# A change to a kernel

A Trainium2 kernel in raw Bass. Each change is traced through the code before it is run; then its result is given, and at the end why.

## The inputs

From the reference program:

~~~python
D_MODEL = 1024
BATCH = 1
SEQ = 1024
DEPTH = 1
HEAD_DIM = 64
ATTN_HEADS_PER_GROUP = 8
DILATED_GROUPS = ((128, 1), (512, 4), (2048, 16))
N_GROUPS = 3
ATTN_WIDTH = ATTN_HEADS_PER_GROUP * HEAD_DIM
N_ATTN_HEADS = N_GROUPS * ATTN_HEADS_PER_GROUP
QBLOCK = 128
N_BUCKETS = 32
MAX_DISTANCE = 2048
RWKV_HEADS = 8
RWKV_HEAD_SIZE = 64
RWKV_WIDTH = RWKV_HEADS * RWKV_HEAD_SIZE
DECAY_LORA = 64
AAA_LORA = 64
GN_EPS = 64e-5
RMS_EPS = 1e-6
QKV_COLS = 3 * N_GROUPS * ATTN_WIDTH
OFF_ATTN_GATE = QKV_COLS
OFF_RWKV = OFF_ATTN_GATE + ATTN_WIDTH
RWKV_SHIFT_COLS = 3 * RWKV_WIDTH + DECAY_LORA + AAA_LORA
OFF_RWKV_GATE = OFF_RWKV + RWKV_SHIFT_COLS
OFF_MERGE = OFF_RWKV_GATE + RWKV_WIDTH
IN_COLS = OFF_MERGE + 2 * D_MODEL
DEPTH_2 = 2
N_A_LAYERS = DEPTH_2 // 2
N_B_LAYERS = DEPTH_2 - N_A_LAYERS
CHUNK = 128
A_WIDTH = 2 * D_MODEL
A_GROUPS = 8
A_GROUP_CH = A_WIDTH // A_GROUPS
N_Q_HEADS = D_MODEL // HEAD_DIM
N_KV_HEADS = 4
Q_PER_KV = N_Q_HEADS // N_KV_HEADS
def setup_inputs(seed=0):
    out = dict(first_inputs(seed))
    for name, value in second_inputs(seed + 1).items():
        if name != "x":
            out[name + "_2"] = value
    return out
def setup_inputs(seed=0):
    import zlib
    import numpy as np
    out = dict(_drawn_inputs(seed))
    spreads = {}
    factors = {'rwkv_ln_b': 5.25, 'a_ln_g_2': 2.926, 'a_ln_b_2': 6.997}
    for name, (base, spread) in spreads.items():
        noise = np.random.default_rng([zlib.crc32(name.encode()), seed]).standard_normal(out[name].shape)
        drawn = base * np.exp(spread * noise) if base else spread * noise
        out[name] = __import__('jax').numpy.asarray(drawn.astype(out[name].dtype))
    for name, factor in factors.items():
        out[name] = (out[name] * factor).astype(out[name].dtype)
    return out
~~~

## The kernel

This version passes the check below. Parts that the changes do not touch are left out, as marked.

~~~python
from contextlib import ExitStack
import math
import numpy as np
import concourse.bass as bass
from concourse import mybir
F32 = mybir.dt.float32
F32R = mybir.dt.float32r
ALU = mybir.AluOpType
ACT = mybir.ActivationFunctionType
P = 128
T = 1024
D = 1024
HALF = 512
KT = D // P
PAIRS = 4
# ... lines 16 to 19 left out
NCH = T // C
# ... lines 21 to 27 left out
EPS = 1e-6
# ... lines 29 to 34 left out
    ident = np.eye(P)
    blocks = (r[:, None] // C == r[None, :] // C)
    ones = np.ones((P, P))
# ... lines 38 to 79 left out
def build(nc, d, out):
    ctx = ExitStack()
    with ctx:
        base = (nc.sbuf_base + 255) // 256 * 256
        def at(name, kb, shape, dt=F32):
            n = int(np.prod(shape[1:])) * 4
            assert kb * KB + n <= 207 * KB + 512, (name, kb, n)
            return nc.alloc_sbuf_tensor_at(name, list(shape), dt, offset=base + int(kb * KB))
        def sem(name):
            return ctx.enter_context(nc.semaphore(name))
        G = [nc.alloc_psum_tensor(f"gemm{h}", [P, HALF], F32) for h in range(2)]
        S2 = nc.alloc_psum_tensor("scores", [P, 2 * HALF], F32)
        PT2 = nc.alloc_psum_tensor("probs_t", [P, 2 * HALF], F32)
        PV = nc.alloc_psum_tensor("weighted", [P, HALF], F32)
        MB = nc.alloc_psum_tensor("max_rows", [P, HALF], F32)
# ... lines 95 to 100 left out
        ident = cst[:, 0:128]
        blocks = cst[:, 128:256]
        ones = cst[:, 256:384]
# ... lines 104 to 111 left out
        gain = {n: prm[:, 8 * i:8 * i + 8] for i, n in enumerate(
            ("pre_norm_gain", "post_norm_gain", "a_pre_g_2", "a_post_g_2", "kv_norm_g_2", "b_pre_g_2", "b_post_g_2"))}
# ... lines 114 to 173 left out
        xt2 = at("x_again", 128, [P, KT, T])
        nsq = at("norm_squares", 192, [P, T])
# ... lines 176 to 181 stand in the diff
        vg_first = [at(f"mlp_vg_first{b}", 178 + 8 * b, [P, HALF]) for b in range(2)]
        vln = at("mlp_v", 128, [P, 8, AW])
# ... lines 184 to 190 left out
        sg = at("mlp_s", 196, [P, T])
        vg = at("mlp_vg", 124, [P, T])
# ... lines 193 to 204 stand in the diff
        pr2 = at("prob2", 76, [P, 2, 4, 256])
        pts2 = at("prob2_t", 84, [P, 4, 256])
        scaled_s = at("scaled_product2", 92, [P, 2, HALF])
# ... lines 208 to 211 left out
        x3_stage, ident_r = at("x3_stage", 204, [P, HALF]), at("ident_r", 206, [P, P], F32R)
# ... lines 213 to 219 left out
        x2_d = nc.dram_tensor("x2_scratch", (P, KT, T), F32).ap()
# ... lines 221 to 223 left out
        def unit(name, w, rows, col, nk=KT):
# ... lines 225 to 251 left out
        U_O = len(units)
        for j in range(KT):
            unit("wo", d["w_out"][0], 0, j * P)
        U_V = len(units)
# ... lines 256 to 262 left out
        U_AO = len(units)
# ... lines 264 to 266 left out
        U_KV = len(units)
# ... lines 268 to 270 left out
        U_QZ = len(units)
# ... lines 272 to 274 left out
        U_BO = len(units)
        for ch in range(2):
# ... lines 277 to 289 left out
        LOW_AFTER = {U_QZ + 5: (0,), U_QZ + 7: (1,), U_QZ + 10: (2,), U_QZ + 12: (3,), U_QZ + 15: (4,), U_QZ + 16: (5,), U_QZ + 17: (6, 7)}
        O_FIRST, O_SECOND = (4, 5, 6, 7), (6, 7, 4, 5)
# ... lines 292 to 305 stand in the diff
                slot_before[u] = last_in[u % 2]
                last_in[u % 2] = u
# ... lines 308 to 313 left out
        SQ_BASE = 28
# ... lines 315 to 317 left out
        ADD_BASE = 21
        ADDS = KT - 2
        sq_add = {U_O + 3: [(SQ_OUT, None, 1)], U_O + 4: [(SQ_OUT, None, 2)], U_O + 6: [(SQ_OUT, None, 3)],
                  U_O + 7: [(SQ_OUT, 0, 4), (SQ_OUT, 0, 5), (SQ_OUT, 0, 6)], U_V: [(SQ_OUT, 1, 6)],
                  U_V + 1: [(SQ_X2, 0, 1), (SQ_OUT, 1, 7), (SQ_X2, 0, 2), (SQ_X2, 0, 3), (SQ_OUT, 1, 4), (SQ_X2, 0, 4), (SQ_X2, 0, 5), (SQ_X2, 0, 6)],
                  U_V + 3: [(SQ_X2, 1, k) for k in range(1, 7)]}
# ... lines 324 to 331 stand in the diff
            counts.update({"in": SIDE_IN, "norm": SIDE_NORM, "bonus": SIDE_BONUS if p else SIDE_BONUS + 4})
            counts.update({f"amat{f}": SIDE_AMAT[f] for f in range(4)})
# ... lines 334 to 336 left out
            first = sorted(range(3 * NCH), key=lambda i: (i % 3 == 0, i))
# ... lines 338 to 354 left out
        def bank_of(u, h):
            return run_no[u, h] % 2
# ... lines 357 to 361 left out
        den_slots = {20 * p + (28 if p < LAST else 26): p for p in range(PAIRS)}
        weight_slots = {20 * p + (29 if p < LAST else 26): p for p in range(PAIRS)}
# ... lines 364 to 369 stand in the diff
            first = n == 0 if g == 0 else (n % 2 == 0 if g == 1 else True)
            return (1,) if first else (0, 1)
# ... lines 372 to 391 left out
        def E(name):
# ... lines 393 to 399 stand in the diff
        g_evac = [E("gemm_evac0"), E("gemm_evac1")]
        bias_in = [E("bias_in0"), E("bias_in1")]
# ... lines 402 to 407 stand in the diff
            last = max(run_no[u, h] for h in range(2)) if u < U_BO else 2 * u + 1
            eng.wait_ge(g_full[last % 2], last // 2 + 1)
        def weight_part(u, low, ks):
            n = ks.stop - ks.start
            if u == U_END - 1:
# ... lines 413 to 418 stand in the diff
            else:
                c0 = 1024 + P * ks.start
                row = wx_v[:, 2 * w_extra[u] + low, c0:c0 + P * n]
            return row.rearrange("p (k c) -> p k c", c=P)
        def weight_tile(u, low, k):
            return weight_part(u, low, slice(k, k + 1))[:, 0, :]
        @block.sync
        def _(sp):
# ... lines 427 to 430 left out
            for u in range(2, U_END):
                name, src, nk = units[u]
                sp.wait_ge(E("w_split"), u - 1)
                dst = raw[:, u % 2, 0:nk, :]
                if u >= U_BO:
                    dst = raw[:, u % 2].rearrange("p k c -> p (k c)").rearrange("p (k n) -> p k n", k=2)
                sp.dma_start(dst, src).then_inc(w_raw[u % 2], 16)
# ... lines 438 to 447 left out
        def _(pool):
            Q = Own(pool, E("pool_chain"))
            def parts(n, size):
                return [slice(i, min(i + size, n)) for i in range(0, n, size)]
            for u in range(U_END):
                nk, s = units[u][2], u % 2
                pool.wait_ge(w_raw[s], 16 * (u // 2 + 1))
                if U_KV <= u < U_BO:
                    g = gain["kv_norm_g_2" if u < U_QZ else "b_pre_g_2"]
                    pool.wait_ge(E("prm_in"), 32)
                    for ks in parts(KT, 2):
                        Q(pool.tensor_tensor(raw[:, s, ks, :], raw[:, s, ks, :], g[:, ks].unsqueeze(2).to_broadcast([P, 2, P]), ALU.mult))
                if u in (U_O + 4, U_O + 5):
# ... lines 461 to 466 stand in the diff
                    Q(pool.tensor_copy(weight_part(u, 0, ks), raw[:, s, ks, :]))
                for ks in parts(nk, 2):
                    Q(pool.tensor_tensor(weight_part(u, 1, ks), raw[:, s, ks, :], weight_part(u, 0, ks).bitcast(F32), ALU.subtract), E("w_split") if ks.stop == nk else None)
                for i in LOW_AFTER.get(u, ()):
# ... lines 471 to 481 stand in the diff
                    for ts in parts(n, 256):
                        cs = slice(first + ts.start, first + ts.stop)
                        Q(pool.tensor_tensor(sq_buf[0][:, cs], sq_buf[0][:, cs], sq_buf[1][:, cs], ALU.add), E("sq_added") if ts.stop == n else None)
                for k in y2_add.get(u, ()):
                    pool.wait_ge(E("sq"), SQ_BASE + k + 1)
                    for ts in parts(T, 256):
                        Q(pool.tensor_tensor(sq_buf[0][:, ts], sq_buf[0][:, ts], sq_buf[1][:, ts], ALU.add), E("sq_added") if ts.stop == T else None)
                for p in range(PAIRS - 1):
                    i = u - 2 - (U_SIDE[p + 1] - 4)
                    if 0 <= i < 3:
                        for h in range(2):
                            pool.wait_ge(*emptied(u - 2, h))
# ... lines 494 to 496 left out
        def _(pe):
            def gemm_step(u, h, k, hi, lo, start=True, stop_=True):
                nk, b = units[u][2], bank_of(u, h)
                if k == 0:
# ... lines 501 to 512 stand in the diff
                for k in range(units[u][2]):
                    if ready:
                        ready(k, h)
                    gemm_step(u, h, k, hi, lo, start, stop_)
            def moving(hi, lo):
                return (lambda k, h: hi[:, k, HALF * h:HALF * h + HALF]), (lambda k, h: lo[:, k, HALF * h:HALF * h + HALF])
# ... lines 519 to 528 left out
            def v_rows(gi):
                u = 10 * (gi // 3) + 3 * (gi % 3) + 2
                for h in range(2):
                    pe.wait_ge(*emptied(u, h))
# ... lines 533 to 538 left out
            def scores(c):
                p, g, t = quads[c]
                gi = 3 * p + g
                for h in range(2):
                    pe.wait_ge(*emptied(10 * p + 3 * g + 1, h))
# ... lines 544 to 552 left out
            def transposes(c):
# ... lines 554 to 557 left out
                pe.wait_ge(E("v_rows"), 2 * (3 * p + g) + 2)
# ... lines 559 to 590 left out
            def spread_weight(p, b):
                th, g = b // 3, b % 3
                pe.wait_ge(E("w_low"), p + 1)
                if 6 * p + b > 0:
                    pe.wait_ge(E("blended"), 6 * p + b)
                pe.matmul(MB[:], pick[:, th * P:th * P + P], weight[p][:, g, :], start=True, stop=True).then_inc(E("w_spread"), 1)
# ... lines 597 to 773 left out
            for j in range(KT):
                for i, src in enumerate((OA, OR)):
# ... lines 776 to 804 stand in the diff
                    gemm_half(U_O + j, h, *MG, ready=(lambda k, h: pe.wait_ge(E("low_part"), PART["m"] + k + 1)) if j == 0 and h == 0 else None)
# ... lines 806 to 815 left out
            def h2_ready(k, h):
                pe.wait_ge(E("low_part"), PART["h2"] + KT * h + k + 1)
            def v_rows_of(g):
                pe.wait_ge(E("scaled_used"), 2 * g + 2)
                if 2 * g > 0:
                    pe.wait_ge(E("vln_rows"), 2 * g)
                for t in range(2):
                    src = vg_first[t][:] if g < 4 else vg[:, halves[t]]
# ... lines 824 to 868 left out
            def y_ready(k0):
                return lambda k, h: pe.wait_ge(E("low_part"), PART["y"] + k0 + k + 1)
            for j in range(KT):
                for kh in range(2):
                    u = U_AO + 2 * j + kh
# ... lines 874 to 905 stand in the diff
                for x, hh, ti in pairwise:
                    n = 2 * t + ti
# ... lines 908 to 912 left out
            def transposes2(c):
# ... lines 914 to 916 left out
                for x, hh, ti in quad:
                    for b in key_blocks2(2 * t + ti):
                        m = pe.transpose(PT2[:, x * 256 + b * P:x * 256 + b * P + P], pr2[:, c % 2, x, b * P:b * P + P], ident)
# ... lines 920 to 925 stand in the diff
                    n = 2 * t + ti
# ... lines 927 to 944 stand in the diff
                if 0 <= c - 2 < 4 * QP:
# ... lines 946 to 950 left out
                if s in x3_slot:
# ... lines 952 to 957 stand in the diff
                for kk in range(2):
                    k, ws = 2 * kp + kk, slice(4 * kk, 4 * kk + 4)
# ... lines 960 to 964 left out
                    first = m0 if kk == 0 else first
                return first, m
            def bank_free(n):
# ... lines 968 to 975 left out
                else:
                    pe.wait_ge(g_evac[n - 6], outs_at_end)
            for ch in range(2):
                for kps in ((0,), (1,), (2,), (3,)) if ch == 0 else ((0,), (1,), (2, 3)):
                    for kp in kps:
                        pe.wait_ge(E("w_split"), U_BO + 4 * ch + kp + 1)
                        pe.wait_ge(E("xn_low"), KT + 2 * kp + 2)
                    for n in range(8):
                        if kps[0] == 0:
                            if ch == 0:
                                bank_free(n)
                            else:
                                pe.wait_ge(E("bo_mul"), n + 1)
                        for kp in kps:
                            first, m = out_part(n, U_BO + 4 * ch + kp)
                        if ch == 1 and kps[0] == 0 and n == 0:
                            first.then_inc(w_used, 1)
# ... lines 993 to 997 left out
        def _(dve):
# ... lines 999 to 1029 left out
                    V(v.tensor_copy(vrows[:, gi % 2, 4 * t:4 * t + 4, :], PT2[:, HALF * t:HALF * t + HALF].rearrange("p (n c) -> p n c", n=4)), E("v_rows"))
# ... lines 1031 to 1065 left out
            def weight_low(p):
                dve.wait_ge(E("w_high"), p + 1)
                V(v.tensor_tensor(weight[p][64:98], rw_max[:], weight[p][0:34].bitcast(F32), ALU.subtract), E("w_low"))
# ... lines 1069 to 1078 left out
            def mixed_in(i):
                dst = (lora[:], *raw_of)[i]
                for h in range(2):
                    dve.wait_ge(*emptied(U_R + i, h))
# ... lines 1083 to 1134 left out
                V(v.tensor_tensor(olo[:, k, :], oF[:, k, :] if k >= 4 else oA[k][:], ohi[:, k, :].bitcast(F32), ALU.subtract), E("low_part"))
# ... lines 1136 to 1263 left out
            def merged_low(j):
                dve.wait_ge(E("high_part"), PART["m"] + j + 1)
                V(v.scalar_tensor_tensor(mlo[:, j, 0, :], gates[:, 2 * j + 1, :], 0.5, mhi[:, j, :].bitcast(F32), ALU.mult, ALU.subtract), E("low_part"))
            for j in range(KT):
                u = U_M + 2 * j
                dve.wait_ge(E(f"load_{j // 2}"), 32)
                for i in range(2):
                    for h in range(2):
                        cs = slice(HALF * h, HALF * h + HALF)
                        wait_full(dve, u + i, h)
                        V(v.scalar_tensor_tensor(gates[:, 2 * j + i, cs], gates[:, 2 * j + i, cs], 1.0, G[h][:], ALU.add, ALU.mult), emptied(u + i, h))
                V(v.tensor_tensor(gates[:, 2 * j + 1, :], gates[:, 2 * j, :], gates[:, 2 * j + 1, :], ALU.add), E("merged"))
                if j:
# ... lines 1277 to 1288 stand in the diff
                dve.wait_ge(E("rstd_full"), norms[0])
            def rstd_in_sbuf(n):
                dve.wait_ge(E("nrs"), n)
            half_n = [0]
            def scaled(u, h, dst):
                n = half_n[0]
                half_n[0] += 1
                wait_full(dve, u, h)
                if n - 1 > 0:
                    dve.wait_ge(E("scaled_used"), n - 1)
                V(v.tensor_tensor(dst, G[bank_of(u, h)][:], nrs[:, HALF * h:HALF * h + HALF], ALU.mult), emptied(u, h))
            g_, g2 = gain["post_norm_gain"], gain["a_pre_g_2"]
            def x2_tile(h, k):
                cs = slice(HALF * h, HALF * h + HALF)
                V(v.scalar_tensor_tensor(y1[:, k, cs], y1[:, k, cs], g_[:, k:k + 1], S2[:, cs], ALU.mult, ALU.mult))
                V(v.tensor_tensor(y1[:, k, cs], y1[:, k, cs], xt2[:, k, cs], ALU.add), E("x2"))
            def h2_low(h, k):
                cs = slice(HALF * h, HALF * h + HALF)
                dve.wait_ge(E("high_part"), PART["h2"] + KT * h + k + 1)
                V(v.scalar_tensor_tensor(h2lo[:, k, cs], y1[:, k, cs], g2[:, k:k + 1], h2hi[:, k, cs].bitcast(F32), ALU.mult, ALU.subtract), E("low_part"))
# ... lines 1309 to 1324 left out
            def gate_z(i):
# ... lines 1326 to 1328 left out
                for h in range(2):
                    dve.wait_ge(E("scaled_used"), 32 + 4 * i + 3 + h)
# ... lines 1331 to 1379 left out
            for i in range(16):
# ... lines 1381 to 1390 left out
                dve.wait_ge(E("scaled_used"), 32 + 4 * i + 2)
# ... lines 1392 to 1394 left out
            for i in range(16):
# ... lines 1396 to 1423 stand in the diff
                dve.wait_ge(E("exp_done"), len(quads) + c)
                for x, hh, ti in quad:
                    lo = P if 2 * t + ti == 0 else 0
                    col = c % 2 * 4 + x
# ... lines 1428 to 1443 left out
            def gated2(c):
                i, t = c // 4, c % 4
                dve.wait_ge(E("pv_full"), len(quads) + c + 1)
                cs = slice(256 * t, 256 * t + 256)
# ... lines 1448 to 1450 left out
            for s in range(S_SLOTS + 1):
# ... lines 1452 to 1457 left out
                for is_z, i, u, h in ends_in.get(s - 1, ()):
                    if is_z:
                        dve.wait_ge(E("scaled_used"), 100 + 2 * i + h + 1)
# ... lines 1461 to 1471 left out
                for is_z, i, u, h in ends_in.get(s, ()):
                    if is_z:
                        scaled(u, h, scaled_s[:, h, :])
                    else:
                        cs = slice(HALF * h, HALF * h + HALF)
# ... lines 1477 to 1479 left out
            acc = (MB[:], S2[:, 0:HALF], S2[:, HALF:], PT2[:, 0:HALF], PT2[:, HALF:], PV[:], G[0][:], G[1][:])
# ... lines 1481 to 1485 left out
            for n in range(8):
                var = row_var[:, n:n + 1]
# ... lines 1488 to 1494 stand in the diff
        @block.scalar
        def _(act):
            A = Own(act, E("act_chain"))
            a = nc.scalar
            act.dma_start(ident, d["shape_consts"][:, 0:128]).then_inc(E("ident_in"), 16)
# ... lines 1500 to 1722 left out
            for k in range(3, 8):
                if k - 3 > 0:
                    act.wait_ge(E("pair_done"), k - 3)
                if k >= 6:
                    act.wait_ge(E("low_part"), PART["o"] + 3 * (k - 6) + 1)
# ... lines 1728 to 1731 left out
            act.wait_ge(w_used, U_O)
# ... lines 1733 to 1735 left out
            def root(n0=0, n1=8, copied=None):
                roots[0] += 1
                act.wait_ge(E("norm_var"), roots[0])
                A(a.activation(stat[:, 344 + n0:344 + n1], stat[:, 344 + n0:344 + n1], ACT.Sqrt), E("norm_sd"))
                if copied:
                    act.wait_ge(E("rstd_full"), roots[0])
                    cs = slice(copied[0] * P, copied[1] * P)
                    A(a.activation(nrs[:, cs], S2[:, cs], ACT.Copy), E("nrs"))
            def square_part(src, k, cs, first, added):
                if added:
                    act.wait_ge(E("sq_added"), added)
                A(a.activation(sq_buf[0 if first else 1][:, cs], src[:, k, cs], ACT.Square), E("sq"))
            def out_half(j, h):
                wait_full(act, U_O + j, h)
# ... lines 1750 to 1752 left out
            def x2_part(h, k):
                cs = slice(HALF * h, HALF * h + HALF)
                act.wait_ge(E("x2"), KT * h + k + 1)
                act.dma_start(x2_d[:, k, cs], y1[:, k, cs]).then_inc(E("x2_out"), 16)
                A(a.activation(h2hi[:, k, cs], y1[:, k, cs], ACT.Copy, scale=g2[:, k:k + 1]), E("high_part"))
                if k == 0:
                    act.wait_ge(E("sq_used"), 1 if h == 0 else 2)
# ... lines 1760 to 1774 left out
            def v_gelu(g, b):
# ... lines 1776 to 1778 left out
                act.wait_ge(*emptied(U_V + i, h))
                src, dst = (scaled_first[b][:], vg_first[b][:]) if g < 4 else (scaled_g[:, b, :], vg[:, HALF * b:HALF * b + HALF])
# ... lines 1781 to 1791 left out
            act.wait_ge(E("low_part"), PART["h2"] + 2 * KT)
            act.dma_start(wsr[:], d["a_w_s_2"][0].rearrange("g t s -> t g s")).then_inc(E("ws_in"), 16)
            act.dma_start(bsb[:], d["a_b_s_2"][0:1].to_broadcast([P, 8, P])).then_inc(E("ws_in"), 16)
# ... lines 1795 to 1813 stand in the diff
                for h in range(2):
                    act.wait_ge(*emptied(U_UZ + 2 * i, h))
# ... lines 1816 to 1825 left out
                for h in range(2):
                    act.wait_ge(*emptied(U_UZ + 2 * i + 1, h))
                    A(a.activation(zg[:, HALF * h:HALF * h + HALF], scaled_g[:, h, :], ACT.Tanh, scale=0.5), E("scaled_used"))
            act.wait_ge(w_used, U_AO)
            for i in range(16):
# ... lines 1831 to 1859 stand in the diff
                src = PT2[:].rearrange("p (n k) -> p n k", n=4)
# ... lines 1861 to 1863 left out
            def exps2(c):
# ... lines 1865 to 1867 left out
                for x, hh, ti in quad:
                    lo = P if 2 * t + ti == 0 else 0
                    col = c % 2 * 4 + x
# ... lines 1871 to 1878 left out
            def residual_rows(j):
                n, ch = j // 2, j % 2
# ... lines 1881 to 1884 left out
                act.dma_start(x3_d[n * P:(n + 1) * P, HALF * ch:HALF * ch + HALF], x3_stage[:]).then_inc(E("x3_out"), 16)
            for s in range(S_SLOTS + 1):
# ... lines 1887 to 1894 left out
                for is_z, i, u, h in ends_in.get(s, ()):
                    if is_z:
                        act.wait_ge(*emptied(u, h))
# ... lines 1898 to 1902 left out
            acc = (MB[:], S2[:, 0:HALF], S2[:, HALF:], PT2[:, 0:HALF], PT2[:, HALF:], PV[:], G[0][:], G[1][:])
            act.wait_ge(w_used, U_BO)
            act.wait_ge(E("x3_out"), 16 * 16)
            act.dma_start(gain_row[:], d["b_post_g_2"].to_broadcast([P, D])).then_inc(E("prm_in"), 16)
# ... lines 1907 to 1909 left out
            for n in range(8):
                act.wait_ge(E("bo_full"), n + 1)
                A(a.activation(sq_junk[:], acc[n], ACT.Square, accum_out=row_sq[:, n:n + 1]), E("squares"))
# ... lines 1913 to 1919 stand in the diff
_INS = ["x", "w_in", "rwkv_w_up", "rwkv_a_up", "w_up_attn", "w_up_rwkv", "w_out", "a_w_in_2", "a_w_s_2", "a_b_s_2", "a_w_out_2",
# ... lines 1921 to 1940 left out
~~~

## The check

Each version is built for the chip and then run in the instruction-level simulator with its race detector on. The run must end, and the outputs must be finite and agree with the reference within bounds. A version can fail by a data race, a semaphore race, a deadlock, NaN or inf, wrong values, a read of memory that it has not written, or a refusal by the build. The simulator fills memory that was never written with NaN and refuses most reads of bytes that still belong to an earlier tile.

## Change 1, to the kernel above

~~~diff
--- before.py
+++ after.py
@@ -176,6 +176,7 @@
         nsum = at("norm_sum", 196, [P, T])
         nrs = at("norm_rstd", 200, [P, T])
         sq_buf = (nsq, nsum)
+        x3_square = (nsum[:, HALF:T], nsum[:, 0:HALF])
         h2hi, h2lo = at("h2_hi", 32, [P, KT, T], F32R), at("h2_lo", 64, [P, KT, T], F32R)
         wx_o, wx_v = at("w_extra_out", 32, [P, 8, 2048], F32R), at("w_extra_v", 160, [P, 4, 2048], F32R)
         scaled_first = [at(f"scaled_first{b}", 162 + 8 * b, [P, HALF]) for b in range(2)]
@@ -193,12 +194,14 @@
         scaled_g = at("scaled_product", 120, [P, 2, HALF])
         yhi, ylo = at("mlp_y_hi", 32, [P, 16, T], F32R), at("mlp_y_lo", 128, [P, 8, AW], F32R)
         y2 = at("block2a_out", 96, [P, KT, T])
-        res = at("residual", 32, [P, KT, T])
-        xnhi, xnlo = at("xn_hi", 128, [P, KT, T], F32R), at("xn_lo", 160, [P, KT, T], F32R)
+        res = [at(f"residual{h}", 48 + 16 * h, [P, KT, HALF]) for h in range(2)]
+        xnhi = [at(f"xn_hi{h}", 128 + 32 * h, [P, KT, HALF], F32R) for h in range(2)]
+        xnlo = [at(f"xn_lo{h}", 144 + 32 * h, [P, KT, HALF], F32R) for h in range(2)]
+        wx_k = at("w_extra_kv", 32, [P, 2, 2, KT, P], F32R)
         kd = at("k_dup", 96, [P, 4, T])
-        vt2 = at("v_rows", 112, [P, 8, 256])
+        v_pairs = at("v_rows", 112, [P, 2, 2, 2, 256])
         q2 = at("q2_t", 120, [P, 2, T])
-        v2T = at("v2_t", 192, [P, T])
+        v2T = [[at(f"v2_t{j}{h}", 124 - 4 * j + 2 * h, [P, HALF]) for h in range(2)] for j in range(2)]
         ys = at("swa_y", 32, [P, QP, T])
         zs2 = at("z2_silu", 64, [P, 2, T])
         neg2 = at("neg_logits2", 72, [P, 4, 256])
@@ -292,14 +295,17 @@
         halves_run = [(0, 0), (1, 0), (0, 1), (1, 1)] + [(u, h) for u in range(2, U_O + 4) for h in range(2)]
         halves_run += [(U_O + j, 0) for j in O_FIRST] + [(U_O + j, 1) for j in O_SECOND]
         halves_run += [(U_V + i, h) for h in range(2) for i in range(4)]
-        halves_run += [(u, h) for u in range(U_V + 4, U_BO) for h in range(2)]
+        halves_run += [(u, h) for u in range(U_V + 4, U_KV) for h in range(2)]
+        halves_run += [(U_KV + j, h) for h in range(2) for j in range(4)]
+        halves_run += [(u, h) for u in range(U_QZ, U_BO) for h in range(2)]
         run_no = {uh: n for n, uh in enumerate(halves_run)}
         out_no, outs = {}, [0, 0]
         for n, (u, h) in enumerate(halves_run):
             out_no[u, h] = outs[n % 2]
             outs[n % 2] += not (U_AO <= u < U_KV and (u - U_AO) % 2 == 0)
         outs_at_end = outs[0]
-        w_extra = {U_O + 4: 0, U_O + 5: 1, U_V + 2: 0, U_V + 3: 1}
+        w_extra = {U_O + 4: 0, U_O + 5: 1, U_V + 2: 0, U_V + 3: 1, U_KV + 1: 0, U_KV + 2: 1}
+        in_max_rows = ((U_KV + 2, 0), (U_KV + 2, 1))
         slot_before, last_in = {}, [None, None]
         for u in range(U_END):
             if u not in w_extra:
@@ -324,8 +330,9 @@
         y2_add = {}
         for k in range(1, KT - 1):
             y2_add.setdefault(U_AO + 2 * k + 3, []).append(k)
-        HALF_STEPS = 3
         SUMS_AT_Y2 = 4
+        SQ_X3 = SQ_BASE + KT + 1
+        ADD_X3 = ADD_BASE + ADDS
         def side_plan(p):
             total = 16 * (U_SIDE[p + 1] - U_SIDE[p])
             counts = {f"pre{f}": SIDE_PRE[f] * (p > 0) for f in range(4)}
@@ -364,6 +371,8 @@
         low_slots = {20 * p + (30 if p < LAST else 27): p for p in range(PAIRS)}
         blend_slots = {20 * p + 31 + b: (p, b) for p in range(LAST) for b in range(6)}
         oa_slots = {20 * p + 38: p for p in range(LAST)}
+        def v_block(n):
+            return v_pairs[:, n % 4 // 2, n // 4, n % 2, :]
         def stat_bank(p, j):
             return (MB[:], S2[:, 0:HALF], S2[:, HALF:], MB[:])[j] if p == LAST else MB[:]
         def key_blocks(g, n):
@@ -393,7 +402,7 @@
             if name not in made:
                 made[name] = sem(name)
             return made[name]
-        PART = {"o": 0, "m": 8, "h2": 16, "y": 32, "xn": 48, "ys": 56}
+        PART = {"o": 0, "m": 8, "h2": 16, "y": 32, "xn": 48, "ys": 64}
         w_raw = [E("w_raw0"), E("w_raw1")]
         g_full = [E("gemm_full0"), E("w_used")]
         w_used = g_full[1]
@@ -402,6 +411,8 @@
         block = ctx.enter_context(nc.Block())
         def emptied(u, h):
             return g_evac[bank_of(u, h)], out_no[u, h] + 1
+        def product(u, h):
+            return MB if (u, h) in in_max_rows else G[bank_of(u, h)]
         def wait_full(eng, u, h):
             eng.wait_ge(g_full[bank_of(u, h)], run_no[u, h] // 2 + 1)
         def wait_used(eng, u):
@@ -413,6 +424,8 @@
                 return (wlo_x if low else whi_x)[:, ks, :]
             if u not in w_extra:
                 return (wlo if low else whi)[:, u % 2, ks, :]
+            if u >= U_KV:
+                return wx_k[:, w_extra[u], low, ks, :]
             if u < U_V:
                 c0 = 1536 + P * (ks.start % 4)
                 row = wx_o[:, 4 * w_extra[u] + 2 * low + ks.start // 4, c0:c0 + P * n]
@@ -461,6 +474,8 @@
                     pool.wait_ge(E("low_part"), PART["m"] + KT)
                 elif u in (U_V + 2, U_V + 3):
                     wait_used(pool, U_O + 5)
+                elif u in w_extra:
+                    wait_used(pool, U_KV - 2)
                 elif 2 <= u < U_END - 1:
                     wait_used(pool, slot_before[u])
                 for ks in parts(nk, 4):
@@ -471,11 +486,6 @@
                     pool.wait_ge(E("high_part"), PART["ys"] + i + 1)
                     for ts in parts(T, 256):
                         Q(pool.tensor_tensor(yslo[:, i, ts], ys[:, i, ts], yshi[i][:, ts].bitcast(F32), ALU.subtract), E("xn_low") if ts.stop == T else None)
-                if u == U_KV + 1:
-                    for k in range(KT):
-                        pool.wait_ge(E("high_part"), PART["xn"] + k + 1)
-                        for ts in parts(T, 256):
-                            Q(pool.tensor_tensor(xnlo[:, k, ts], y2[:, k, ts], xnhi[:, k, ts].bitcast(F32), ALU.subtract), E("xn_low") if ts.stop == T else None)
                 for made_at, h, k in sq_add.get(u, ()):
                     pool.wait_ge(E("sq"), made_at[h, k])
                     first, n = (0, T) if h is None else (HALF * h, HALF)
@@ -501,12 +511,12 @@
                     if h == 0:
                         pe.wait_ge(E("w_split"), u + 1)
                     if start and out_no[u, h]:
-                        pe.wait_ge(g_evac[b], out_no[u, h])
+                        pe.wait_ge(g_evac[b], out_no[u, h] - ((u, h) in in_max_rows))
                 first, last = start and k == 0, stop_ and k == nk - 1
-                w_high, w_low = weight_tile(u, 0, k), weight_tile(u, 1, k)
-                pe.matmul(G[b][:], w_high, hi(k, h), start=first, stop=False)
-                pe.matmul(G[b][:], w_high, lo(k, h), start=False, stop=False)
-                m = pe.matmul(G[b][:], w_low, hi(k, h), start=False, stop=last)
+                w_high, w_low, dst = weight_tile(u, 0, k), weight_tile(u, 1, k), product(u, h)
+                pe.matmul(dst[:], w_high, hi(k, h), start=first, stop=False)
+                pe.matmul(dst[:], w_high, lo(k, h), start=False, stop=False)
+                m = pe.matmul(dst[:], w_low, hi(k, h), start=False, stop=last)
                 if k == nk - 1:
                     m.then_inc(g_full[b], 1)
             def gemm_half(u, h, hi, lo, ready=None, start=True, stop_=True):
@@ -776,29 +786,29 @@
                     for h in range(2):
                         gemm_half(U_M + 2 * j + i, h, *src, ready=(lambda k, h: pe.wait_ge(E("low_part"), PART["o"] + 4 * i + k + 1)) if j + h == 0 else None)
             steps = [0]
-            def sum_cols(buf, n0, n1, start, stop_):
+            def sum_cols(buf, n0, n1, start, stop_, into=PV):
                 for i in range(n0, n1):
-                    m = pe.matmul(PV[:, i:i + 1], buf[:, i * P:i * P + P], ones[:, 0:1], start=start and i == n0, stop=stop_ and i == n1 - 1)
+                    m = pe.matmul(into[:, i:i + 1], buf[:, i * P:i * P + P], ones[:, 0:1], start=start and i == n0, stop=stop_ and i == n1 - 1)
                 return m
-            def sum_half(h, last, added, made_at):
+            def sum_half(h, last, added, made_at, into=PV):
                 pe.wait_ge(E("sq_added"), added)
-                sum_cols(sq_buf[0], 4 * h, 4 * h + 4, True, False)
+                sum_cols(sq_buf[0], 4 * h, 4 * h + 4, True, False, into)
                 pe.wait_ge(E("sq"), made_at)
-                sum_cols(sq_buf[1], 4 * h, 4 * h + 4, False, True).then_inc(E("sq_used"), 1)
+                sum_cols(sq_buf[1], 4 * h, 4 * h + 4, False, True, into).then_inc(E("sq_used"), 1)
             def spread_cols(n0, n1):
                 steps[0] += 1
                 pe.wait_ge(E("rstd"), steps[0])
                 for i in range(n0, n1):
                     m = pe.transpose(S2[:, i * P:i * P + P], stat[:, 344 + i:345 + i].to_broadcast([P, P]), ident)
                 m.then_inc(E("rstd_full"), 1)
-            def sum_y2():
-                pe.wait_ge(E("sq_added"), ADD_BASE + ADDS)
-                sum_cols(sq_buf[0], 0, 8, True, False)
-                pe.wait_ge(E("sq"), SQ_BASE + KT)
-                sum_cols(sq_buf[1], 0, 8, False, True).then_inc(E("sq_used"), 1)
-            def sum_x3(k):
-                pe.wait_ge(E("sq"), SQ_BASE + KT + k + 1)
-                sum_cols(sq_buf[k % 2], 0, 8, k == 0, k == KT - 1).then_inc(E("sq_used"), 1)
+            def sum_y2(h):
+                sum_half(h, KT - 1, ADD_BASE + ADDS, SQ_BASE + KT + h, MB)
+            def sum_x3_first(k):
+                pe.wait_ge(E("sq"), SQ_X3 + k + 1)
+                sum_cols(sq_buf[k % 2], 0, 4, k == 0, k == KT - 1).then_inc(E("sq_used"), 1)
+            def sum_x3_second():
+                pe.wait_ge(E("sq_added"), ADD_X3 + KT - 1)
+                sum_cols(sq_buf[0], 4, 8, True, True).then_inc(E("sq_used"), 1)
             MG = moving(mhi, mlo[:, :, 0, :])
             for j in range(4):
                 for h in range(2):
@@ -874,32 +884,58 @@
                     src = (lambda k, h, kh=kh: yhi[:, 8 * kh + k, HALF * h:HALF * h + HALF],
                            lambda k, h, kh=kh: ylo[:, 4 * h:4 * h + 4, (8 * kh + k) * P:(8 * kh + k + 1) * P])
                     for h in range(2):
-                        gemm_half(u, h, *src, ready=y_ready(8 * kh) if j == 0 else None, start=kh == 0, stop_=kh == 1)
-            sum_y2()
-            spread_cols(0, 8)
-            XN = moving(xnhi, xnlo)
+                        if u < U_KV - 1 or h == 0:
+                            gemm_half(u, h, *src, ready=y_ready(8 * kh) if j == 0 else None, start=kh == 0, stop_=kh == 1)
+                            continue
+                        for k in range(KT):
+                            gemm_step(u, h, k, *src, False, True)
+                            if k == 2:
+                                sum_y2(0)
+                            if k == 4:
+                                spread_cols(0, 4)
+            XN = (lambda k, h: xnhi[h][:, k, :]), (lambda k, h: xnlo[h][:, k, :])
             for k in range(KT):
-                sum_x3(k)
-                pe.wait_ge(E("xn_low"), k + 1)
-                for h in range(2):
-                    gemm_step(U_KV, h, k, *XN)
-            spread_cols(0, 8)
-            for j in range(4):
-                if j:
-                    for h in range(2):
-                        gemm_half(U_KV + j, h, *XN)
-                if j >= 2:
-                    for h in range(2):
-                        pe.wait_ge(*emptied(U_KV + j, h))
-                    if j - 2 > 0:
-                        pe.wait_ge(E("v2_rows"), j - 2)
-                    for n in range(8):
-                        m = pe.transpose(PT2[:, n * P:n * P + P], v2T[:, n * P:n * P + P], ident)
-                    m.then_inc(E("v2_tr"), 1)
+                pe.wait_ge(E("low_part"), PART["xn"] + k + 1)
+                for j in range(2):
+                    gemm_step(U_KV + j, 0, k, *XN)
+                if k == 0:
+                    sum_y2(1)
+                else:
+                    sum_x3_first(k - 1)
+                if k == 4:
+                    spread_cols(4, 8)
+            sum_x3_first(KT - 1)
+            for k in range(KT):
+                gemm_step(U_KV + 2, 0, k, *XN)
+                if k == 2:
+                    spread_cols(0, 4)
+            gemm_half(U_KV + 3, 0, *XN)
+            for k in range(KT):
+                pe.wait_ge(E("low_part"), PART["xn"] + KT + k + 1)
+                for j in range(2):
+                    gemm_step(U_KV + j, 1, k, *XN)
+            def v_rows2(j, h):
+                pe.wait_ge(*emptied(U_KV + 2 + j, h))
+                if h:
+                    pe.wait_ge(E("v2_rows"), j + 1)
+                for n in range(4):
+                    m = pe.transpose(PT2[:, (4 * j + n) * P:(4 * j + n + 1) * P], v2T[j][h][:, n * P:n * P + P], ident)
+                m.then_inc(E("v2_tr"), 1)
+            for j in range(2):
+                v_rows2(j, 0)
+            for k in range(KT):
+                gemm_step(U_KV + 2, 1, k, *XN)
+                if k == 1:
+                    sum_x3_second()
+                if k == 4:
+                    spread_cols(4, 8)
+            gemm_half(U_KV + 3, 1, *XN)
             def key_blocks2(n):
                 return (1,) if n == 0 else (0, 1)
             def scores2(c):
                 i, t = c // 4, c % 4
+                if c == 0:
+                    pe.wait_ge(E("scaled_used"), 100)
                 for h in range(2):
                     pe.wait_ge(*emptied(unit_q[i], h))
                 pe.wait_ge(E("ttr_done"), len(quads) + c)
@@ -920,6 +956,8 @@
                 m.then_inc(E("pt_full"), 1)
             def weighted2(c):
                 i, t = c // 4, c % 4
+                if c == 0:
+                    pe.wait_ge(E("v2_rows"), 4)
                 pe.wait_ge(E("pt_done"), len(quads) + c + 1)
                 pe.wait_ge(E("pv_free"), len(quads) + c)
                 for ti in range(2):
@@ -927,18 +965,17 @@
                     bs = key_blocks2(n)
                     for b in bs:
                         for hh in range(2):
-                            m = pe.matmul(PV[rows2[hh], ti * P:ti * P + P], vt2[:, n - 1 + b, 64 * (i // 2):64 * (i // 2) + 64], pts2[:, 2 * hh + ti, b * P:b * P + P],
+                            m = pe.matmul(PV[rows2[hh], ti * P:ti * P + P], v_block(n - 1 + b)[:, 64 * (i // 2):64 * (i // 2) + 64], pts2[:, 2 * hh + ti, b * P:b * P + P],
                                           start=b == bs[0], stop=b == 1)
                 m.then_inc(E("pv_full"), 1)
-            pe.wait_ge(E("v2_rows"), 2)
-            pe.wait_ge(E("scaled_used"), 100)
             def residual_rows(j):
                 n, ch = j // 2, j % 2
                 pe.wait_ge(E("x3_sb"), j + 1)
                 for i in range(4):
                     o = MB[:, i * P:i * P + P]
-                    pe.matmul(o, xnhi[:, 4 * ch + i, n * P:n * P + P], ident_r[:], start=True, stop=False)
-                    m = pe.matmul(o, xnlo[:, 4 * ch + i, n * P:n * P + P], ident_r[:], start=False, stop=True)
+                    rows = slice(n % 4 * P, n % 4 * P + P)
+                    pe.matmul(o, xnhi[n // 4][:, 4 * ch + i, rows], ident_r[:], start=True, stop=False)
+                    m = pe.matmul(o, xnlo[n // 4][:, 4 * ch + i, rows], ident_r[:], start=False, stop=True)
                 m.then_inc(E("x3_rows"), 1)
             for s in range(S_SLOTS):
                 c = s - 3
@@ -952,6 +989,9 @@
                     residual_rows(x3_slot[s])
                 for e in range(step_in[s], step_in[s + 1]):
                     gemm_step(U_QZ + e // 16, e // 8 % 2, e % 8, *XN)
+                if s == 0:
+                    for j in range(2):
+                        v_rows2(j, 1)
             acc = (MB[:], S2[:, 0:HALF], S2[:, HALF:], PT2[:, 0:HALF], PT2[:, HALF:], PV[:], G[0][:], G[1][:])
             def out_part(n, u):
                 kp = (u - U_BO) % 4
@@ -1277,12 +1317,12 @@
                     merged_low(j - 1)
             merged_low(KT - 1)
             norms = [0]
-            SUMS_DONE = (1, 3, 4, 5, 5 + KT)
-            def rstd(n0=0, n1=8):
+            SUMS_DONE = (1, 3, 4, 5, 6, 6 + KT, 7 + KT)
+            def rstd(n0=0, n1=8, sums=PV):
                 norms[0] += 1
                 col = stat[:, 344 + n0:344 + n1]
                 dve.wait_ge(E("sq_used"), SUMS_DONE[norms[0] - 1])
-                V(v.tensor_scalar(col, PV[:, n0:n1], 1.0 / D, EPS, ALU.mult, ALU.add), E("norm_var"))
+                V(v.tensor_scalar(col, sums[:, n0:n1], 1.0 / D, EPS, ALU.mult, ALU.add), E("norm_var"))
                 dve.wait_ge(E("norm_sd"), norms[0])
                 V(v.reciprocal(col, col), E("rstd"))
             def rstd_in_psum():
@@ -1396,28 +1436,69 @@
                 dve.wait_ge(E("high_part"), PART["y"] + i + 1)
                 V(v.tensor_tensor(ylo[:, :, i * P:i * P + P], vln[:, :, i * P:i * P + P], yhi[:, i, :].bitcast(F32).rearrange("p (n t) -> p n t", n=8),
                                   ALU.subtract), E("low_part"))
-            rstd()
+            g_ = gain["a_post_g_2"]
+            def x3_tile(h, k):
+                cs = slice(HALF * h, HALF * h + HALF)
+                V(v.scalar_tensor_tensor(y2[:, k, cs], y2[:, k, cs], g_[:, k:k + 1], S2[:, cs], ALU.mult, ALU.mult))
+                V(v.tensor_tensor(y2[:, k, cs], y2[:, k, cs], res[h][:, k, :], ALU.add), E("x3"))
+            def xn_low(h, k):
+                cs = slice(HALF * h, HALF * h + HALF)
+                dve.wait_ge(E("high_part"), PART["xn"] + KT * h + k + 1)
+                V(v.tensor_tensor(xnlo[h][:, k, :], y2[:, k, cs], xnhi[h][:, k, :].bitcast(F32), ALU.subtract), E("low_part"))
+            def x3_square_added(k):
+                dve.wait_ge(E("sq"), SQ_X3 + KT + k + 1)
+                acc = sq_buf[0][:, HALF:T]
+                V(v.tensor_tensor(acc, acc, x3_square[(k - 1) % 2], ALU.add), (E("sq_added"), ADD_X3 + k))
+            def key_part(j, h):
+                scaled(U_KV + j, h, scaled_s[:, j, :])
+            def value_part(j, h):
+                u = U_KV + 2 + j
+                wait_full(dve, u, h)
+                V(v.tensor_tensor(v2T[j][h][:], product(u, h)[:], nrs[:, HALF * h:HALF * h + HALF], ALU.mult), emptied(u, h))
+            def value_rows(j, h):
+                dve.wait_ge(E("v2_tr"), 2 * h + j + 1)
+                rows = PT2[:, HALF * j:HALF * j + HALF].rearrange("p (a b c) -> p a b c", a=2, b=2)
+                V(v.tensor_copy(v_pairs[:, :, h, :, j * P:j * P + P], rows), E("v2_rows"))
+            rstd(0, 4, MB)
             rstd_in_psum()
             dve.wait_ge(E("res_in"), 16)
-            g_ = gain["a_post_g_2"]
             for k in range(KT):
-                V(v.scalar_tensor_tensor(y2[:, k, :], y2[:, k, :], g_[:, k:k + 1], S2[:], ALU.mult, ALU.mult))
-                V(v.tensor_tensor(y2[:, k, :], y2[:, k, :], res[:, k, :], ALU.add), E("x3"))
-            rstd()
-            rstd_in_sbuf(3)
+                x3_tile(0, k)
+                if k:
+                    xn_low(0, k - 1)
+                if k == 3:
+                    rstd(4, 8, MB)
+            xn_low(0, KT - 1)
+            rstd_in_psum()
+            dve.wait_ge(E("res_in"), 32)
+            for k in range(KT):
+                x3_tile(1, k)
+                if k:
+                    xn_low(1, k - 1)
+                if k > 1:
+                    x3_square_added(k - 1)
+                if k == 0:
+                    rstd(0, 4)
+                if k == 1:
+                    rstd_in_sbuf(3)
+                    for j in range(2):
+                        key_part(j, 0)
+                if k == 3:
+                    value_part(0, 0)
+                if k == 5:
+                    value_part(1, 0)
+            xn_low(1, KT - 1)
+            x3_square_added(KT - 1)
+            rstd(4, 8)
             for j in range(2):
-                for h in range(2):
-                    scaled(U_KV + j, h, scaled_s[:, h, :])
+                value_rows(j, 0)
+            rstd_in_sbuf(4)
             for j in range(2):
-                u = U_KV + 2 + j
-                for h in range(2):
-                    cs = slice(HALF * h, HALF * h + HALF)
-                    wait_full(dve, u, h)
-                    if j > 0:
-                        dve.wait_ge(E("v2_tr"), j)
-                    V(v.tensor_tensor(v2T[:, cs], G[h][:], nrs[:, cs], ALU.mult), emptied(u, h))
-                dve.wait_ge(E("v2_tr"), j + 1)
-                V(v.tensor_copy(vt2[:, :, j * P:j * P + P], PT2[:].rearrange("p (n c) -> p n c", n=8)), E("v2_rows"))
+                key_part(j, 1)
+            for j in range(2):
+                value_part(j, 1)
+            for j in range(2):
+                value_rows(j, 1)
             def biased2(c):
                 i, t = c // 4, c % 4
                 dve.wait_ge(E("s_full"), len(quads) + c + 1)
@@ -1488,7 +1569,7 @@
                 dve.wait_ge(E("squares"), 4 + 8 + n + 1)
                 V(v.scalar_tensor_tensor(var, row_sq[:, 8 + n:9 + n], 1.0 / D, row_sq[:, n:n + 1], ALU.mult, ALU.add), E("norm_var"))
                 V(v.tensor_tensor(yg[:, n, HALF:], acc[n], gain_row[:, HALF:], ALU.mult))
-                dve.wait_ge(E("norm_sd"), 5 + n + 1)
+                dve.wait_ge(E("norm_sd"), 7 + n + 1)
                 V(v.reciprocal(var, var))
                 dve.wait_ge(E(f"load_{n}"), 48 if n < 4 else 32)
                 V(v.scalar_tensor_tensor(yg[:, n, :], yg[:, n, :], var, x3r[:, n, :], ALU.mult, ALU.add), E("row_done"))
@@ -1795,19 +1876,19 @@
             for g in range(3, 16):
                 for b in range(2):
                     v_gelu(g, b)
-            def square(src, k, norm):
+            def square(src, k):
                 if k < 2:
-                    act.wait_ge(E("sq_used"), SUMS_AT_Y2 + norm)
-                elif norm == 0:
+                    act.wait_ge(E("sq_used"), SUMS_AT_Y2)
+                else:
                     act.wait_ge(E("sq_added"), ADD_BASE + k - 1)
-                else:
-                    act.wait_ge(E("sq_used"), SUMS_AT_Y2 + 1 + k - 1)
-                A(a.activation(sq_buf[min(k, 1) if norm == 0 else k % 2][:], src[:, k, :], ACT.Square), E("sq"))
+                A(a.activation(sq_buf[min(k, 1)][:], src[:, k, :], ACT.Square), E("sq"))
+            def product_part(u, dst, j, h):
+                wait_full(act, u, h)
+                A(a.activation(dst[:, j, HALF * h:HALF * h + HALF], G[h][:], ACT.Copy), emptied(u, h))
             def product_tile(u, dst, j):
                 for h in range(2):
-                    wait_full(act, u, h)
-                    A(a.activation(dst[:, j, HALF * h:HALF * h + HALF], G[h][:], ACT.Copy), emptied(u, h))
-                square(dst, j, 0)
+                    product_part(u, dst, j, h)
+                square(dst, j)
             for i in range(16):
                 if i > 0:
                     act.wait_ge(E("u_used"), i)
@@ -1831,29 +1912,63 @@
                 act.wait_ge(E("y_mlp"), i + 1)
                 A(a.activation(yhi[:, i, :].rearrange("p (n t) -> p n t", n=8), vln[:, :, i * P:i * P + P], ACT.Copy), E("high_part"))
             load_table(ACT.Sqrt)
-            for j in range(KT):
-                if j == KT - 1:
+            for j in range(KT - 1):
+                product_tile(U_AO + 2 * j + 1, y2, j)
+            for h in range(2):
+                cs = slice(HALF * h, HALF * h + HALF)
+                if h == 0:
                     act.wait_ge(w_used, U_KV - 1)
-                    act.dma_start(res[:], x2_d).then_inc(E("res_in"), 16)
-                product_tile(U_AO + 2 * j + 1, y2, j)
-            root()
+                    act.dma_start(res[h][:], x2_d[:, :, cs]).then_inc(E("res_in"), 16)
+                product_part(U_KV - 1, y2, KT - 1, h)
+                if h == 0:
+                    act.wait_ge(E("sq_added"), ADD_BASE + ADDS)
+                else:
+                    act.dma_start(res[h][:], x2_d[:, :, cs]).then_inc(E("res_in"), 16)
+                A(a.activation(sq_buf[1][:, cs], y2[:, KT - 1, cs], ACT.Square), E("sq"))
+                if h == 0:
+                    root(0, 4)
+            def x3_part(h, k):
+                cs = slice(HALF * h, HALF * h + HALF)
+                act.wait_ge(E("x3"), KT * h + k + 1)
+                A(a.activation(xnhi[h][:, k, :], y2[:, k, cs], ACT.Copy), E("high_part"))
+                if h == 0:
+                    act.wait_ge(E("sq_used"), SUMS_AT_Y2 + 1 if k < 2 else SUMS_AT_Y2 + 2 + k - 1)
+                    dst = sq_buf[k % 2][:, cs]
+                else:
+                    if k == 0:
+                        act.wait_ge(E("sq_used"), SUMS_AT_Y2 + 2)
+                    elif k == 2:
+                        act.wait_ge(E("sq_used"), SUMS_AT_Y2 + 2 + KT)
+                    elif k > 2:
+                        act.wait_ge(E("sq_added"), ADD_X3 + k - 2)
+                    dst = x3_square[(k - 1) % 2] if k else sq_buf[0][:, cs]
+                A(a.activation(dst, y2[:, k, cs], ACT.Square), E("sq"))
+            lo_ = slice(0, 64)
+            def key_copies(j, h):
+                act.wait_ge(*emptied(U_KV + j, h))
+                cs = slice(HALF * h, HALF * h + HALF)
+                for m in range(2):
+                    src = scaled_s[(lo_, hi_)[m], j, :]
+                    A(a.activation(kd[lo_, 2 * j + m, cs], src, ACT.Copy))
+                    A(a.activation(kd[hi_, 2 * j + m, cs], src, ACT.Copy), E("scaled_used") if m else None)
             for k in range(KT):
-                act.wait_ge(E("x3"), k + 1)
-                A(a.activation(xnhi[:, k, :], y2[:, k, :], ACT.Copy), E("high_part"))
-                square(y2, k, 1)
-            root(copied=(0, 8))
+                if k == 3:
+                    root(4, 8)
+                x3_part(0, k)
+            for k in range(KT):
+                if k == 1:
+                    root(0, 4, (0, 4))
+                x3_part(1, k)
+                if k in (4, 5):
+                    if k == 4:
+                        act.wait_ge(E("low_part"), PART["xn"] + KT)
+                    key_copies(k - 4, 0)
+            root(4, 8, (4, 8))
             load_table(ACT.Exp)
             A(a.activation(ident_r[:], ident, ACT.Copy), E("x3_sb"))
-            lo_ = slice(0, 64)
-            act.wait_ge(E("xn_low"), 8)
+            act.wait_ge(E("low_part"), PART["xn"] + 2 * KT)
             for j in range(2):
-                for h in range(2):
-                    act.wait_ge(*emptied(U_KV + j, h))
-                    cs = slice(HALF * h, HALF * h + HALF)
-                    for m in range(2):
-                        src = scaled_s[(lo_, hi_)[m], h, :]
-                        A(a.activation(kd[lo_, 2 * j + m, cs], src, ACT.Copy))
-                        A(a.activation(kd[hi_, 2 * j + m, cs], src, ACT.Copy), E("scaled_used") if m else None)
+                key_copies(j, 1)
             def copy_back2(c):
                 act.wait_ge(E("pt_full"), len(quads) + c + 1)
                 act.wait_ge(E("pv_full"), len(quads) + c)
@@ -1913,7 +2028,7 @@
             for n in range(8):
                 act.wait_ge(E("bo_full"), 8 + n + 1)
                 A(a.activation(sq_junk[:], acc[n], ACT.Square, accum_out=row_sq[:, 8 + n:9 + n]), E("squares"))
-                act.wait_ge(E("norm_var"), 5 + n + 1)
+                act.wait_ge(E("norm_var"), 7 + n + 1)
                 A(a.activation(row_var[:, n:n + 1], row_var[:, n:n + 1], ACT.Sqrt), E("norm_sd"))
 _VECTORS = ["pre_norm_gain", "post_norm_gain", "a_pre_g_2", "a_post_g_2", "kv_norm_g_2", "b_pre_g_2", "b_post_g_2", "rwkv_shift_mix",
             "rwkv_w0", "rwkv_a0", "rwkv_k_k", "rwkv_k_a", "rwkv_r_k", "rwkv_ln_w", "rwkv_ln_b", "a_ln_g_2", "a_ln_b_2"]
~~~

### Trace

1. The diff, in order.
   - Layout: `x3_square` aliases `nsum`. `res`, `xnhi`, `xnlo` are split by half. New `wx_k` at 32. `v_pairs` at 112. Four `v2T` tiles at 120 to 128.
   - `halves_run` now runs U_KV..U_KV+3 by half; `w_extra` gains entries and `in_max_rows` is new.
   - Constants: SQ_X3, ADD_X3, `PART["ys"]` = 64. Helpers `v_block` and `product`.
   - Pool: a new wait for extra slots; the `xnlo` block at `u == U_KV + 1` is removed.
   - PE: the `gemm_step` destination and evacuation wait, sums into MB or PV, a new KV order, `v_rows2`, moved waits, `residual_rows` indices.
   - DVE: SUMS_DONE, `rstd(sums)`, half-wise x3, low parts, adds, K and V products.
   - Activation: half-wise copies, squares and roots; `norm_var` offset 7, with `norm_sd` offset 7 on DVE.

2. Layout. `res[0]` is 48-64 KiB and `res[1]` 64-80, over `yhi` tiles 4-7 and 8-11. `res[0]` is loaded after `act.wait_ge(w_used, U_KV - 1)`. Run (U_KV-2, 1) has number 2(U_KV-2)+1, so its count is U_KV-1, and tiles 4-7 are then read out. `res[1]` is loaded after `product_part(U_KV - 1, y2, KT - 1, 1)`, which waits for the full product. `wx_k` takes 2*2*8*128*4 = 16 KiB, 32-48, over `yhi` 0-3, whose last reader is U_KV-2; Pool has `wait_used(pool, U_KV - 2)`. All three close.

3. Do `kd`, `v_pairs` and `v2T` overwrite live `y2` (96-128)? `kd[.., 2*j+m, h]` lies on `y2` tile 2j+m, half h; Activation waits for `low_part` at `PART["xn"] + KT` before half 0 and +2*KT before half 1. `v2T[0][0]` at 124 is `y2` tile 7, half 0. Its Square precedes the `sq_used` 14 that DVE's `rstd(0, 4)` waited for. `v_pairs[:, a, h]` sits at 112+4a+2h, which is tile 4+a, half h: the same half in `value_rows`. For n = 0, 5, 7, `v_block` gives (a,h,b) = (0,0,0), (0,1,1), (1,1,1), matching the writer's split of four blocks. No overlap is live.

4. Evacuation counts. With a = the count of bank 0 before U_KV, `out_no` is a, a+1, a+2, a+3 for (U_KV,0), (U_KV+2,0), (U_KV,1), (U_KV+2,1). (U_KV+2,0) writes MB and waits for a. MB's y2 sums have been read, because `spread_cols(4, 8)` at k == 4 waited for `rstd`. (U_KV,1) waits for a+2, which DVE reaches at `value_part(0, 0)`. (U_KV+2,1) waits for a+2, exactly when MB is read out. Bank 1 uses plain counts; (U_KV+3,0) needs `key_part(1, 0)`, which needs `nrs` 3, made through the spread inside U_KV+2. The order is acyclic.

5. Sums. Four `sq_used` precede y2; then the y2 halves give 5 and 6, the eight x3 sums reach 14, the second half 15. SUMS_DONE has seven entries ending 5, 6, 14, 15. `sq` after tiles 0-6 is SQ_BASE+7, then +8 and +9, so SQ_X3 = SQ_BASE+9 agrees. The root count before the final rows is 3+4 = 7, as the new offsets have it. PE's spread of columns 0-3 writes S2's first bank while DVE reads its second: separate banks, which the Trainium skill's "PSUM — Partial Sum Buffer" page allows.

6. Square buffers for half 1. k=0 waits for `sq_used` 6. k=1 writes `nsum[:, HALF:T]`. k=2 writes `nsum[:, 0:HALF]` after `sq_used` 14. k=3 waits for ADD_X3+1 and k=7 for ADD_X3+5, the last reader of that buffer in each case. DVE's adds give ADD_X3+1 to ADD_X3+7, and PE waits for ADD_X3+7. Pool's last add, ADD_BASE+6, came earlier through `sum_y2`. Consistent.

7. `PART`. `low_part` stands at 48 after y; sixteen `xn_low(h, k)` calls take it to 64. `high_part` likewise gains 16, so `PART["ys"]` = 64 matches Pool's wait for `PART["ys"] + i + 1`. That closes for both of these semaphores.

8. The removed Pool block also carried increments. It issued `E("xn_low") if ts.stop == T` once per k: eight increments of `xn_low`. The DVE function named `xn_low` increments `E("low_part")`, not that semaphore. Who still waits on `E("xn_low")`? The Activation wait for 8 became a `low_part` wait, and PE's wait for k+1 became one too. A third remains in unchanged printed code, in the output projection: `pe.wait_ge(E("xn_low"), KT + 2 * kp + 2)`.

9. Counting it. Remaining increments come from `for i in LOW_AFTER.get(u, ())`, one per i at `ts.stop == T`. LOW_AFTER holds (0), (1), (2), (3), (4), (5), (6, 7): eight. Before the change the total was 8+8 = 16, and the waits were 10, 12, 14, 16 for kp = 0..3, ending exactly at the total. After it the maximum is 8, while the first wait, ch = 0, kp = 0, asks for 10.

10. Could an omitted line supply the other eight? Omitted lines are the same in both versions. Had they incremented `xn_low`, the old wait for KT+2*kp+2 would have been met before `yslo` tiles 2*kp and 2*kp+1 were made. The old counts balance without any. No diff hunk alters this wait: the printed PE hunk ends at `v_rows2(j, 1)` and the next one is in DVE code.

11. Consequence. PE stops at kp = 0 before any `out_part`. `bo_full` is then never raised by it, and Activation's `act.wait_ge(E("bo_full"), n + 1)` waits as well, so no row is finished. Pool's eight increments depend on `high_part` and not on PE passing this point, so the final value is 8 on every schedule.

12. Remaining places. `residual_rows` with n = 5, ch = 0 reads `xnhi[1]`, rows 128-255, the right columns. In slot 0, `v_rows2(j, 1)` waits for `emptied(U_KV + 2 + j, 1)`, which DVE raises before its slot loop, and DVE's `value_rows(j, 1)` waits for `v2_tr` 3 and 4. How many gemm steps slot 0 holds is left out; nothing printed shows a cycle there.

13. Weighing. Layout, bank and norm counts agree wherever they can be followed, and no earlier race or unwritten read appeared. The orphaned wait is certain on all schedules: `xn_low` tops out at 8 against a demand of 10. The forecast is a hang at the start of the output projection.

Verdict before the run: it deadlocks (chance of passing: 3 in 100).

### Result

The version failed with a semaphore race.

~~~text
SemaphoreRace: Activation (I-28052) increments semaphore 248:res_in from 16 to 32 and is not ordered after DVE (I-23852)'s wait for it >= 16, which can be met by Activation (I-28039) (incremented it to 16) and also by this update: on hardware the wait may pass after either.
~~~

## Trying a fix

The change splits the `res` load in two. Both Activation DMAs add 16 to `res_in`: I-28039 for `res[0]`, I-28052 for `res[1]`. DVE's wait for 16 (I-23852) must mean `res[0]` has landed, but the second `act.dma_start(res[h][:], x2_d[:, :, cs])` is issued without waiting for the first's completion or for DVE. Its increments can fill the count first. A repair must order the second update after the first; an Activation wait for 16 before that issue does so without another semaphore.

Steps 8 and 9 found a separate fault: removing Pool's `xnlo` block leaves eight `xn_low` increments, while PE asks for `KT + 2 * kp + 2`, first 10. The demand must become 2, 4, 6, 8, without the `KT`.

~~~diff
--- before.py
+++ after.py
@@ -1020,5 +1020,5 @@
                     for kp in kps:
                         pe.wait_ge(E("w_split"), U_BO + 4 * ch + kp + 1)
-                        pe.wait_ge(E("xn_low"), KT + 2 * kp + 2)
+                        pe.wait_ge(E("xn_low"), 2 * kp + 2)
                     for n in range(8):
                         if kps[0] == 0:
@@ -1924,4 +1924,5 @@
                     act.wait_ge(E("sq_added"), ADD_BASE + ADDS)
                 else:
+                    act.wait_ge(E("res_in"), 16)
                     act.dma_start(res[h][:], x2_d[:, :, cs]).then_inc(E("res_in"), 16)
                 A(a.activation(sq_buf[1][:, cs], y2[:, KT - 1, cs], ACT.Square), E("sq"))
~~~

The first load completes without help from a later instruction, so Activation's wait for 16 adds no cycle; the second update then follows every increment that DVE's wait counted. PE's waits end at 8, exactly what Pool supplies after the eight `yslo` tiles. No memory or semaphore is added. The remaining risk is a left-out line that still counts on the old `xn_low` total, or a hazard in the reordered K and V part that the stop hid. Chance of passing: 77 in 100.

The patched version passed the check.

The run confirms that the patched version passes; it was not run on a chip. The new Activation wait cures the race, and it keeps the two residual loads from overlapping. "A repair must order the second update after the first" is too narrow: with a semaphore of its own, waited for in place of the count of 32, the second load would need no such order. "Without waiting … for DVE" is too wide: the (U_KV-1, 1) product already waits, through `spread_cols(0, 4)`, for DVE's `rstd(0, 4, MB)`. The `xn_low` hunk was not tested alone.

## Why change 1 failed

An increment that a wait did not count is safe when ordered after that wait, or after the increments it counted; here neither held. The Trainium skill's "DMA: Bandwidth & Descriptors" page makes it a chip hazard: sixteen engines finish independently, so `x3_tile(0, k)` could read stale `res[0]` bytes. Corruption on a chip was not run. Before the change, one residual DMA stood against one wait.

The trace in hindsight. Step 2 visited `res[0]` and `res[1]` but checked only when their memory became free. No step counted `res_in`, although the diff prints both DMAs, both increments and the waits for 16 and 32. Step 13 then said that no earlier race had appeared.

Asking what orders the second increment after DVE's wait for 16, or after the first load's completion, would have shown the gap. The chain through `product_part(U_KV - 1, y2, KT - 1, 1)` reaches back to DVE's `rstd(0, 4, MB)`, which comes before that wait, and does not include the first load's landing.

The arithmetic of steps 8 to 10 holds, and the patched version lowers the demand to `2 * kp + 2`. The hang itself was not run. It lies in the output projection, well after the residual waits, so step 13 was wrong to rank it as the first failure.

To carry over. When one DMA is split into two on the same semaphore and a consumer waits for the first alone, check that the second is issued only after the consumer's wait for the first has passed or after the first has landed in full; otherwise a wait for 16 does not identify which transfer landed.
